# A change to a kernel

A Trainium2 kernel in raw Bass. Each change is traced through the code before it is run; then its result is given, and at the end why.

## The inputs

From the reference program:

~~~python
D_MODEL = 2048
BATCH = 1
SEQ = 256
DEPTH = 1
GRID_W = 64
CTX_LEN = 256
EPS = 1e-6
MLA_HEADS = 8
MLA_NOPE = 128
MLA_ROPE = 64
MLA_V = 128
MLA_Q_RANK = 512
MLA_KV_RANK = 512
MLA_SCALE = (MLA_NOPE + MLA_ROPE) ** -0.5
ROPE_BASE = 10000.0
NA_HEADS = 4
NA_HEAD_DIM = 128
NA_KH = 8
NA_KW = 16
NA_SCALE = NA_HEAD_DIM ** -0.5
FN_GROUPS = 4
FN_CH = 128
MLA_WIDTH = MLA_HEADS * MLA_V
NA_WIDTH = NA_HEADS * NA_HEAD_DIM
FN_WIDTH = FN_GROUPS * FN_CH
MIX_WIDTH = MLA_WIDTH + NA_WIDTH + FN_WIDTH
IN_SPLITS = (MLA_Q_RANK, MLA_KV_RANK, MLA_ROPE, NA_WIDTH, NA_WIDTH, NA_WIDTH, FN_WIDTH)
IN_COLS = sum(IN_SPLITS)
D_FF = 5632
CONV_W = 3
Q_BLOCK = 128
HEAD_DIM = 64
A_Q_HEADS = 16
A_KV_HEADS = 4
A_GROUP = A_Q_HEADS // A_KV_HEADS
WINDOW = 128
B_HEADS = 16
BLOCK = 128
D_FF_2 = ((8 * D_MODEL // 3 + 255) // 256) * 256
A_Q_W = A_Q_HEADS * HEAD_DIM
A_KV_W = A_KV_HEADS * HEAD_DIM
B_W = B_HEADS * HEAD_DIM
IN_WIDTH = sum(IN_SPLITS_2)
_drawn_inputs = setup_inputs
def setup_inputs(seed=0):
    out = dict(first_inputs(seed))
    for name, value in second_inputs(seed + 1).items():
        if name != "x":
            out[name + "_2"] = value
    return out
def setup_inputs(seed=0):
    import zlib
    import numpy as np
    out = dict(_drawn_inputs(seed))
    spreads = {}
    factors = {'g_attn': 7.577,
     'g_ffn': 3.292,
     'g_q': 8.0,
     'g_kv': 8.0,
     'na_rpb': 8.0,
     'conv_b': 4.058,
     'norm_mix_g_2': 5.144,
     'sink_logits_2': 17.777,
     'norm_ffn_g_2': 4.065,
     'norm_final_g_2': 7.653}
    for name, (base, spread) in spreads.items():
        noise = np.random.default_rng([zlib.crc32(name.encode()), seed]).standard_normal(out[name].shape)
        drawn = base * np.exp(spread * noise) if base else spread * noise
        out[name] = __import__('jax').numpy.asarray(drawn.astype(out[name].dtype))
    for name, factor in factors.items():
        out[name] = (out[name] * factor).astype(out[name].dtype)
    return out
~~~

## The kernel

This version passes the check below. Parts that the changes do not touch are left out, as marked.

~~~python
from contextlib import ExitStack
import numpy as np
import concourse.bass as bass
from concourse import mybir
F32 = mybir.dt.float32
F32R = mybir.dt.float32r
ALU = mybir.AluOpType
ACT = mybir.ActivationFunctionType
AX_X = mybir.AxisListType.X
P = 128
D = 2048
T = 256
KT = D // P
# ... lines 14 to 17 left out
LEAD = R
LAG = 2
CH = 1024
GW = 512
CPG = KT // 2
EPS = 1e-6
BIG = 1e30
MLA_H, NOPE, ROPE, VD, RANK = 8, 128, 64, 128, 512
RT = RANK // P
MLA_SCALE = (NOPE + ROPE) ** -0.5
NA_H, NA_ROWS, GRID_W, NA_KH, NA_KW = 4, 4, 64, 8, 16
NA_SCALE = 128 ** -0.5
FN_G = 4
HEADS = MLA_H + NA_H
# ... lines 32 to 38 left out
for _name, _n in (("b_first", 4 * KT), ("b_late", 4 * KT), ("g_attn", KT), ("g_ffn", KT),
                  ("g_q", RT), ("g_kv", RT), ("conv_w", 3 * 2 * FT), ("conv_b", 2 * FT),
                  ("g_final", KT), ("g_mix2", KT), ("g_ffn2", KT), ("g_final2", KT),
                  ("sink", 2 * A_H), ("eps", 1)):
# ... lines 43 to 47 left out
for _kt in range(KT):
    for _i in range(4):
        CHUNKS.append(("mod", 4 * _kt + _i))
# ... lines 51 to 57 stand in the diff
    _stage(_s, _n)
N_CHUNKS = len(CHUNKS)
AT = {q: c for c, q in enumerate(CHUNKS)}
BASE = {s: AT[(s, 0)] for s in dict.fromkeys(q[0] for q in CHUNKS)}
def mod_end(kt):
    return AT[("mod", 4 * kt + 3)]
N_EXTRA = 2 * 4 * KT
EXTRA = {AT[("kr", 1)]: 1}
for _s, _per in (("kn", 2), ("vn", 2), ("ukn", 2), ("ukv", 2), ("qn", 2), ("f", 2)):
# ... lines 67 to 79 left out
SEQ = []
for _c in range(N_CHUNKS):
    SEQ.append(("weights", _c))
    for _ in range(EXTRA.get(_c, 0)):
        SEQ.append(("extra", sum(q[0] == "extra" for q in SEQ)))
POS = {q: i for i, q in enumerate(SEQ)}
FIRST_EXTRA = {}
_n = 0
# ... lines 88 to 95 stand in the diff
               ("bra", 16), ("brb", 16), ("out2", 16), ("up2", 88), ("down2", 16)):
    SUMS[_s] = N_SUMS
    N_SUMS += _n
# ... lines 99 to 101 left out
for _s, _n in (("kva", 2), ("vb", 4)):
# ... lines 103 to 106 left out
for _i, (_s, _n) in enumerate((("ffn", KT), ("fin", KT), ("mix2", KT), ("ffn2", KT), ("fin2", KT))):
    NORM[_s] = (_t, 0, _i, _n)
    _t += 0 if _s == "fin" else _n
def host_tables():
# ... lines 111 to 116 left out
    for half, where in enumerate((pos // GRID_W, pos % GRID_W)):
# ... lines 118 to 136 left out
    dft = np.concatenate([cl[:P], cl[P:], np.cos(angc) * ortho, -np.sin(angc) * ortho], axis=1).astype(f)
# ... lines 138 to 149 left out
def two_blocks(nc, stream, cvec_d, c_bc_d, vecs_d, xc_d, x_d, rpb, w_fnet, base_tab, rope_tab, dft_tab, na_mask,
               stick_tab, dist_tab, outT):
    ctx = ExitStack()
    with ctx:
        def sem(name):
            return ctx.enter_context(nc.semaphore(name))
        top = [-(-nc.sbuf_base // 32) * 32]
        def place(name, shape, dt=F32, at=None):
            size = 4 * int(np.prod(shape[1:]))
            if at is None:
                at = top[0]
                top[0] += -(-size // 32) * 32
            assert at + size <= nc.sbuf_usable_end, (name, at + size - nc.sbuf_usable_end)
            return nc.alloc_sbuf_tensor_at(name, shape, dt, offset=at), at
        K1 = 1024
        raw, _ = place("raw", [P, RR, CH])
        hi, _ = place("hi", [P, R, CH], F32R)
        lo, _ = place("lo", [P, R, CH], F32R)
        x, home = place("x", [P, KT, T])
        tmp, tmp_at = place("tmp", [P, 4, T])
        base, _ = place("base", [P, 2 * P + 2])
        ident, ones, pick = base[:, 0:P], base[:, P:2 * P], base[0:4, 2 * P:2 * P + 2]
        vecs, _ = place("vecs", [P, NV])
        cvec, _ = place("cvec", [P, 2, KT])
        csil, _ = place("csil", [P, KT, 2])
        csplit, _ = place("csplit", [P, KT, 4], F32R)
        mrows, _ = place("mrows", [P, 2, 2 * P])
        first_mod, _ = place("first_mod", [P, KT, 4])
        first_gain, _ = place("first_gain", [P, KT, 2])
        late_part, _ = place("late_part", [P, 4 * KT, 2])
# ... lines 180 to 186 stand in the diff
        cos, sin, rot = rope[:, 0:T], rope[:, T:2 * T], rope[:, 2 * T:2 * T + P]
        top[0] += (32 - top[0]) % 128
        pair, both_at = place("pair", [P, KT, 2, T], F32R)
        reg = top[0]
        assert reg + 96 * K1 <= nc.sbuf_usable_end, reg + 96 * K1 - nc.sbuf_usable_end
        both, _ = place("both", [P, KT, 2, 2, T], F32R, both_at)
        holes, _ = place("holes", [P, 2 * KT, 2, T], F32, both_at)
        xc, _ = place("xc", [P, KT, 2, T], at=reg + 32 * K1)
        kn, _ = place("kn", [P, NA_H, 2, T], at=reg + 32 * K1)
        vn, _ = place("vn", [P, 4, GW], at=reg + 40 * K1)
        cqn, _ = place("cqn", [P, RT, 2, T], F32R, reg + 48 * K1)
        qn, _ = place("qn", [P, NA_H, T], at=reg + 48 * K1)
        f_sb, _ = place("f_sb", [P, 2, GW], at=reg + 52 * K1)
        bias, _ = place("bias", [P, NA_H, 2, T], at=reg + 56 * K1)
        ckvn, _ = place("ckvn", [P, RT, 2, 2 * T], F32R, reg + 64 * K1)
        prob, _ = place("prob", [P, 2, 2, 2 * T], at=reg + 64 * K1)
        probT, _ = place("probT", [P, 2, 4, T], at=reg + 72 * K1)
        c_bc, _ = place("c_bc", [P, D], at=reg + 80 * K1)
        qnope, _ = place("qnope", [P, MLA_H, T], at=home)
# ... lines 206 to 215 stand in the diff
        gate, _ = place("gate", [P, 4, T], at=reg + 88 * K1)
        val, _ = place("val", [P, 4, T], at=reg + 92 * K1)
        qa, _ = place("qa", [P, PAIRS, T], at=reg)
        ka, _ = place("ka", [P, 2, T], at=reg + 8 * K1)
        va, _ = place("va", [P, 2, A_KV * HD], at=reg + 10 * K1)
        qkb, _ = place("qkb", [P, 2 * PAIRS, T], at=reg + 12 * K1)
        vb, _ = place("vb", [P, 2, B_H * HD], at=reg + 28 * K1)
        gates, _ = place("gates", [P, 2 * KT, T], at=reg + 36 * K1)
        W3 = 3 * P
        sa, _ = place("sa", [P, 2, 2, W3], at=reg + 68 * K1)
        saT, _ = place("saT", [P, 2, 2, W3], at=reg + 74 * K1)
        sp_, _ = place("sp_", [P, 2, 2, W3], at=reg + 80 * K1)
        zb, _ = place("zb", [P, 3, 2, W3], at=reg + 86 * K1)
        lnb, _ = place("lnb", [P, 2, W3], at=tmp_at)
        dist, _ = place("dist", [P, 2 * P], at=reg + 95 * K1)
        stick, _ = place("stick", [P, 4 * P], at=rope_at)
        pair2, _ = place("pair2", [P, KT, 2, T], F32R, reg)
        ps = ctx.enter_context(nc.psum_tensor("ps", [P, 8, 512], F32))
# ... lines 234 to 236 left out
        def half(bank, i):
            return ps[:, bank, i * T:(i + 1) * T]
        def by_two(v):
            return v.rearrange("p (s t) -> p s t", s=2)
        def knope(h):
            return holes[:, KT + 2 * h:KT + 2 * h + 2, 1, :]
        def v_of(k, h):
            return holes[:, 4 * k + h // 2, 1, (h % 2) * VD:(h % 2 + 1) * VD]
        landed = [sem(f"landed{i}") for i in range(RR)]
        s_c, s_cbc, s_vecs, s_base, s_rope = sem("c_landed"), sem("cbc_landed"), sem("vecs_landed"), sem("base_landed"), sem("rope_landed")
        s_xc, s_dft, s_bias, s_stick, s_dist = sem("xc_landed"), sem("dft_landed"), sem("bias_landed"), sem("stick_landed"), sem("dist_landed")
        x_again, stored = sem("x_again"), sem("stored")
        hi_ready, lo_ready, weights_used, extra_used = sem("hi_ready"), sem("lo_ready"), sem("weights_used"), sem("extra_used")
        silu_c, c_ready, csplit_hi, csplit_lo = sem("silu_c"), sem("c_ready"), sem("csplit_hi"), sem("csplit_lo")
        sqx_piece, sqx_added, sqx_sum, stdx, rinvx = sem("sqx_piece"), sem("sqx_added"), sem("sqx_sum"), sem("stdx"), sem("rinvx")
# ... lines 252 to 260 left out
        uq_copied, uk_copied, v_copied = sem("uq_copied"), sem("uk_copied"), sem("v_copied")
        q_turned, q_sin, q_cos, q_roped = sem("q_turned"), sem("q_sin"), sem("q_cos"), sem("q_roped")
        qn_copied, f_copied = sem("qn_copied"), sem("f_copied")
        scores, biased, maxed, negmax = sem("scores"), sem("biased"), sem("maxed"), sem("negmax")
# ... lines 265 to 270 stand in the diff
                                                              sem("spec_copied"), sem("fn_done"))
# ... lines 272 to 293 left out
        def split_hi(e, a, b):
            for c in range(a, min(b, N_CHUNKS)):
                p = POS[("weights", c)]
                e.wait_ge(landed[p % RR], 16 * (p // RR + 1))
                if c >= R:
                    e.wait_ge(weights_used, c - R + 1)
                if CHUNKS[c][0] == "kr":
                    src = raw_of(p)[:, 0:CH // 2].rearrange("p (k n) -> p k n", n=ROPE)
                    dst = hi[:, c % R, :].rearrange("p (k j n) -> p k j n", j=2, n=ROPE)
                    e.activation(dst[:, :, 0], src, ACT.Copy)
                    e.activation(dst[:, :, 1], src, ACT.Copy).then_inc(hi_ready, 1)
                else:
                    e.activation(hi[:, c % R, :], raw_of(p), ACT.Copy).then_inc(hi_ready, 1)
        def split_lo(e, a, b):
            for c in range(a, min(b, N_CHUNKS)):
                p = POS[("weights", c)]
                e.wait_ge(hi_ready, c + 1)
                if CHUNKS[c][0] == "kr":
                    src = raw_of(p)[:, 0:CH // 2].rearrange("p (k n) -> p k n", n=ROPE)
                    dst = lo[:, c % R, :].rearrange("p (k j n) -> p k j n", j=2, n=ROPE)
                    top_ = hi[:, c % R, :].rearrange("p (k j n) -> p k j n", j=2, n=ROPE)
                    e.tensor_tensor(dst[:, :, 0], src, top_[:, :, 0].bitcast(F32), ALU.subtract)
                    e.tensor_tensor(dst[:, :, 1], src, top_[:, :, 1].bitcast(F32), ALU.subtract).then_inc(lo_ready, 1)
                else:
                    e.tensor_tensor(lo[:, c % R, :], raw_of(p), hi[:, c % R, :].bitcast(F32), ALU.subtract)\
                        .then_inc(lo_ready, 1)
                for i in range(FIRST_EXTRA[c], FIRST_EXTRA[c] + EXTRA.get(c, 0)):
                    late_dot(e, i)
# ... lines 322 to 364 left out
        def tok(tt):
            return slice(tt * P, (tt + 1) * P)
        @block.sync
        def _(e):
            e.dma_start(cvec[:], cvec_d).then_inc(s_c, 16)
            e.dma_start(base[:], base_tab).then_inc(s_base, 16)
            def load(p):
                if p >= RR:
                    kind, i = SEQ[p - RR]
                    if kind == "weights":
                        e.wait_ge(lo_ready, i + 1)
                    else:
                        e.wait_ge(extra_used, i + 1)
                if SEQ[p][0] == "weights" and CHUNKS[SEQ[p][1]][0] == "kr":
# ... lines 379 to 395 stand in the diff
                e.wait_ge(scaled, NORM["fin2"][0] + 4 * (i + 1))
# ... lines 397 to 401 left out
        def square(e, n, src, scale=None):
            if n >= 2:
                e.wait_ge(sq_added, n - 1)
            if scale is None:
                e.activation(sq_slot[:, n % 2], src, ACT.Square).then_inc(sq_piece, 1)
            else:
                e.activation(sq_slot[:, n % 2, 0], src[:, 0], ACT.Square, scale=scale[:, 0:1])
                e.activation(sq_slot[:, n % 2, 1], src[:, 1], ACT.Square, scale=scale[:, 1:2]).then_inc(sq_piece, 1)
        def add_square(e, n, acc, first, apart=1):
            e.wait_ge(sq_piece, n + 1)
            if first:
                e.tensor_copy(acc, sq_slot[:, n % 2]).then_inc(sq_added, 1)
# ... lines 414 to 439 left out
        _n = 0
        for _s in ("ffn", "mix2", "ffn2"):
# ... lines 442 to 479 left out
        def _(e):
# ... lines 481 to 490 left out
            e.tensor_tensor(sq_acc[:, 0], sq_slot[:, 0], sq_slot[:, 1], ALU.add).then_inc(c_added, 1)
            for m in range(1, RT):
                e.wait_ge(c_sq, 2 + m + 1)
                e.wait_ge(c_added, m)
                e.tensor_tensor(sq_acc[:, 1], sq_acc[:, 1], sq_slot[:, (m - 1) % 2], ALU.add).then_inc(c_added, 1)
        @block.scalar
        def _(e):
            e.wait_ge(s_c, 16)
# ... lines 499 to 505 stand in the diff
                    e.wait_ge(mod_turned, kt - 1)
                e.activation(mrows[0:4, kt % 2, :], ps[0:4, 6, 0:2 * P], ACT.Copy).then_inc(mod_rows, 1)
            def first_hi(kt):
                t = tmp[:, 2 * (kt % 2):2 * (kt % 2) + 2, :]
                e.wait_ge(xc_scaled, kt + 1)
                e.wait_ge(gain_ready, kt + 1)
                for v in range(2):
                    e.activation(t[:, v, :], t[:, v, :], ACT.Identity, bias=first_mod[:, kt, 2 + v:3 + v],
# ... lines 514 to 548 stand in the diff
            first_hi(KT - 1)
            at += 1
            to = BASE["kn"] + 2
            split_hi(e, at, to)
            at = to
            e.wait_ge(weights_used, AT[("a", KT - 1)] + 1)
            for b in range(2):
                e.activation(sq_slot[:, b], by_two(ps[:, b, :]), ACT.Square).then_inc(c_sq, 1)
# ... lines 557 to 559 left out
            for m in range(RT):
# ... lines 561 to 565 left out
                e.activation(dst, by_two(ps[:, 2 + m, :]), ACT.Square).then_inc(c_sq, 1)
                e.activation(ckvn[:, m, 0, :], ps[:, 2 + m, :], ACT.Copy, scale=vec("g_kv", m)).then_inc(ckv_hi, 1)
            def upto(a, stage, n):
                b = BASE[stage] + n + LEAD
                split_hi(e, a, b)
                return b
# ... lines 572 to 591 left out
            e.wait_ge(weights_used, BASE["vn"] + CPG)
            for tt in range(4):
                e.activation(vn[:, tt, :], ps[:, 3 + tt, :], ACT.Copy).then_inc(vn_copied, 1)
            for r in range(NA_ROWS):
                a0 = NA_KH - 1 - r
                src = rpb[:, :, a0:a0 + NA_ROWS, :].rearrange("w h a c -> w h (a c)")
                e.dma_start(bias[(r % 2) * GRID_W:(r % 2 + 1) * GRID_W, :, r // 2, :], src).then_inc(s_bias, 16)
            e.dma_start(mask[:], na_mask).then_inc(s_bias, 16)
            at = upto(at, "ukv", 2)
            for gg in range(2):
                e.wait_ge(weights_used, BASE["ukv"] + 2 * (gg + 1))
                e.wait_ge(c_rinv, 3)
                for tt in range(4):
                    bk = ((1, 2, 3, 4), (5, 6, 7, 0))[gg][tt]
                    e.activation(holes[:, 4 * tt + 2 * gg:4 * tt + 2 * gg + 2, 1, :], by_two(ps[:, bk, :]), ACT.Copy,
# ... lines 607 to 615 stand in the diff
                        e.wait_ge(flipped, n - 3)
                    src = ps[:, 3 + n % 3, :] if h < MLA_H else prob[:, h % 2, t, :]
                    e.activation(prob[:, h % 2, t, :], src, ACT.Exp, bias=small[:, 24 + n:25 + n],
# ... lines 619 to 646 stand in the diff
                    e.wait_ge(flipped, i + 1)
# ... lines 648 to 665 stand in the diff
                    if hh < MLA_H:
                        e.activation(qnope[:, hh, :], half(0, hh % 2), ACT.Copy).then_inc(o_raw, 1)
                    else:
                        e.activation(pair[:, hh, 0, :], half(0, hh % 2), ACT.Copy).then_inc(on_hi, 1)
            def onto_x(at, stage, size, squares_of):
# ... lines 671 to 673 left out
                for g in range(4):
                    to = min(b + (g + 1) * size + LEAD + CPG, end - 1)
# ... lines 676 to 822 left out
            for g in range(4):
# ... lines 824 to 826 left out
                for m in range(4):
                    t = 4 * g + m
                    e.wait_ge(merged, t + 1)
                    e.activation(pair2[:, t, 0, :], gates[:, t, :], ACT.Copy).then_inc(m_hi, 1)
# ... lines 831 to 837 left out
        def _(e):
# ... lines 839 to 845 stand in the diff
                e.wait_ge(mod_ready, kt + 1)
                e.scalar_tensor_tensor(out=first_gain[:, kt], in0=first_mod[:, kt, 0:2], scalar=1.0,
                                       in1=vec("g_attn", kt).to_broadcast([P, 2]), op0=ALU.add, op1=ALU.mult)\
                    .then_inc(gain_ready, 1)
            def first_lo(kt):
# ... lines 851 to 885 stand in the diff
            for m in range(RT):
                e.wait_ge(cq_hi, m + 1 if m % 2 else m + 2)
                e.scalar_tensor_tensor(out=cqn[:, m, 1, :], in0=half(m // 2, m % 2), scalar=vec("g_q", m),
                                       in1=cqn[:, m, 0, :].bitcast(F32), op0=ALU.mult, op1=ALU.subtract).then_inc(cq_lo, 1)
            for m in range(RT):
                e.wait_ge(ckv_hi, m + 1)
                e.scalar_tensor_tensor(out=ckvn[:, m, 1, :], in0=ps[:, 2 + m, :], scalar=vec("g_kv", m),
                                       in1=ckvn[:, m, 0, :].bitcast(F32), op0=ALU.mult, op1=ALU.subtract).then_inc(ckv_lo, 1)
            def upto(a, stage, n):
                b = BASE[stage] + n + LEAD
                split_lo(e, a, b)
                return b
# ... lines 898 to 902 left out
            e.tensor_tensor(tmp[:, 2, :], half(2, 0), sin, ALU.mult).then_inc(kr_mul, 1)
            e.wait_ge(kr_mul, 2)
            e.tensor_tensor(kre[0:64, 0, :], tmp[0:64, 1, :], tmp[0:64, 2, :], ALU.add).then_inc(kr_roped, 1)
# ... lines 906 to 944 left out
            N = 2 * HEADS
            for n in range(N + 2):
                h, t = n // 2, n % 2
                if n < N:
                    e.wait_ge(scores, n + 1)
                    bk = ps[:, 3 + n % 3, :]
                    if h >= MLA_H:
# ... lines 952 to 959 left out
                        e.wait_ge(biased, 2 * (n - 2 * MLA_H + 1))
# ... lines 961 to 963 left out
                    e.wait_ge(maxed, n + 1)
# ... lines 965 to 977 stand in the diff
                    v = bias[:, n - 2].rearrange("p t (a c) -> p (t a) c", c=GRID_W)
                    e.tensor_tensor(v, v, mask[:].unsqueeze(1).to_broadcast([P, 2 * NA_ROWS, GRID_W]), ALU.add)\
                        .then_inc(bias_masked, 1)
                if n < N:
                    e.wait_ge(exps, n + 1)
                    e.reciprocal(small[:, 72 + n:73 + n], small[:, 48 + n:49 + n]).then_inc(recips, 1)
# ... lines 984 to 1006 stand in the diff
                    .then_inc(sums_ready, 1)
            def add_onto_x(t, src, gt):
                g = 1.0 if gt is None else late[:, gt + t:gt + t + 1]
                e.scalar_tensor_tensor(out=x[:, t, :], in0=src, scalar=g, in1=x[:, t, :], op0=ALU.mult, op1=ALU.add)\
# ... lines 1011 to 1014 left out
            def squared(name):
                def add(g):
# ... lines 1017 to 1019 left out
            def onto_x(at, stage, size, gt, end, squared_):
                b = BASE[stage]
                for g in range(4):
                    to = min(b + (g + 1) * size + LEAD, end - 1)
# ... lines 1024 to 1038 left out
            for g in range(4):
                to = min(b + (g + 1) * CPG + LEAD, end - 1)
# ... lines 1041 to 1278 left out
        def _(e):
# ... lines 1280 to 1307 left out
            def first(kt):
# ... lines 1309 to 1318 left out
                r.then_inc(weights_used, 1)
            def rotary(i):
# ... lines 1321 to 1323 left out
                    e.wait_ge(mod_rows, KT)
# ... lines 1325 to 1340 stand in the diff
            first(KT - 2)
# ... lines 1342 to 1442 left out
            def score(n):
                h, q, out = n // 2, tok(n % 2), ps[:, 3 + n % 3, :]
                if n < 3:
                    e.wait_ge(v_copied, (3, 4, 5)[n])
                elif n - 3 < 2 * MLA_H:
                    e.wait_ge(exps, n - 2)
                else:
                    e.wait_ge(biased, 2 * (n - 3 - 2 * MLA_H + 1))
                if h < MLA_H:
                    if n == 0:
                        e.wait_ge(q_roped, 2)
                        e.wait_ge(uk_copied, MLA_H)
# ... lines 1455 to 1458 left out
                else:
                    if n == 2 * MLA_H:
                        e.wait_ge(qn_copied, 2)
                    g = h - MLA_H
                    m = e.matmul(out, qn[:, g, q], kn[:, g].rearrange("p s t -> p (s t)"), start=True, stop=True)
# ... lines 1464 to 1476 stand in the diff
                if h == 0:
                    e.wait_ge(v_copied, 8)
                elif h <= MLA_H:
                    e.wait_ge(o_raw, h)
                else:
                    e.wait_ge(on_lo, h - MLA_H)
                for k in range(4):
                    v = v_of(k, h) if h < MLA_H else vn[:, k, tok(h - MLA_H)]
                    m = e.matmul(half(0, h % 2), v, probT[:, h % 2, k, :], start=(k == 0), stop=(k == 3))
                m.then_inc(mixed, 1)
            def qn_chunk(i):
# ... lines 1488 to 1494 stand in the diff
                                 split_view(lo, c, 2, GW)[:, k, tok(m)])
                r.then_inc(weights_used, 1)
            def f_chunk(i):
# ... lines 1498 to 1504 stand in the diff
                        r = tokens(e, ps[:, 1 + tt, :], split_view(hi, c, 2, GW)[:, k], split_view(lo, c, 2, GW)[:, k],
# ... lines 1506 to 1546 stand in the diff
                                  i == 0 and k == 0 and m % 2 == 0, i == CPG - 1 and k == 1)
# ... lines 1548 to 1576 stand in the diff
                        r = features(e, banks[m], whi[:, m * P:(m + 1) * P], wlo[:, m * P:(m + 1) * P], act(kt), first_, last)
# ... lines 1578 to 1585 left out
            e.wait_ge(exps, N)
            e.wait_ge(flips_copied, N)
# ... lines 1588 to 1804 left out
def lay_stream(g):
# ... lines 1806 to 1809 left out
    def rows(w, k0, n, *cols):
        r = np.concatenate([w[k0 * P:(k0 + n) * P, a:b] for a, b in cols], axis=1)
        return r.reshape(n, P, -1).transpose(1, 0, 2).reshape(P, -1)
# ... lines 1813 to 1830 left out
        elif s in ("qn", "kn", "vn", "f"):
# ... lines 1832 to 1843 left out
        elif s in ("up", "up2"):
# ... lines 1845 to 1847 left out
        elif s in ("down", "down2"):
# ... lines 1849 to 1851 left out
        elif s in ("kva", "qkb", "vb", "gates"):
            out[p] = plain(w_in2, i, CPG, {"kva": 1024, "qkb": 1536, "vb": 3584, "gates": 4608}[s])
        elif s in ("bra", "brb"):
# ... lines 1855 to 1858 left out
def lay_out(inputs):
# ... lines 1860 to 1884 left out
    out = dict(
        stream=lay_stream(g), cvec=np.stack([cols(g["c"]), cols(g["c_ctx"])], axis=1),
        c_bc=np.broadcast_to(g["c"].reshape(1, D), (P, D)), vecs=vecs,
        xc=np.stack([tiles(g["x"]), tiles(g["ctx"])], axis=2), x=tiles(g["x"]), rpb=toeplitz(g["na_rpb"][0]),
        w_fnet=g["w_fnet"][0])
# ... lines 1890 to 1905 left out
~~~

## The check

Each version is built for the chip and then run in the instruction-level simulator with its race detector on. The run must end, and the outputs must be finite and agree with the reference within bounds. A version can fail by a data race, a semaphore race, a deadlock, NaN or inf, wrong values, a read of memory that it has not written, or a refusal by the build. The simulator fills memory that was never written with NaN and refuses most reads of bytes that still belong to an earlier tile. The race detector takes semaphore waits and drains, with what follows from them, as order. Queue order serves between TensorE's matmuls and transposes, except in the row-tile case below; on another engine it does not order a compute instruction's write after an earlier compute instruction's read, whatever the distance. It also counts as data races, when nothing orders them, two engines on one PSUM bank and 32-partition quadrant, reads included; two matmuls from different row tiles of one tiling mode into one bank and quadrant; and two Pool instructions in which different Q7 cores both read or both write the same 16 partitions, the cores being counted from each operand's start partition. A wait on an engine's compute instruction covers its earlier compute instructions. Most reads of SBUF or PSUM bytes last written under another tensor's name are refused, padding included.

## Change 1, to the kernel above

~~~diff
--- before.py
+++ after.py
@@ -51,7 +51,7 @@
     if LAG <= _kt:
         CHUNKS.append(("a", _kt - LAG))
 CHUNKS += [("a", KT - 2), ("kr", 0), ("a", KT - 1), ("kr", 1)]
-for _s, _n in (("kn", CPG), ("vn", CPG), ("uqn", 4), ("uqr", 2), ("ukn", 4), ("ukv", 4), ("qn", CPG), ("f", CPG),
+for _s, _n in (("kn", CPG), ("vn", CPG), ("uqn", 4), ("uqr", 2), ("ukn", 4), ("ukv", 4), ("f", CPG), ("qn", CPG),
                ("out", 4 * CPG), ("up", 22 * CPG), ("down", 2 * FT),
                ("qa", 2 * CPG), ("kva", CPG), ("qkb", 4 * CPG), ("vb", 2 * CPG), ("gates", 8 * CPG),
                ("bra", 16), ("brb", 16), ("out2", 4 * CPG), ("up2", 22 * CPG), ("down2", 2 * FT)):
@@ -88,8 +88,11 @@
 for _c in range(N_CHUNKS):
     FIRST_EXTRA[_c] = _n
     _n += EXTRA.get(_c, 0)
-OUT_K = [0, 1, 2, 3, 6, 7, 4, 5]
+OUT_K = [0, 2, 1, 3, 6, 7, 4, 5]
 TURN = 2 * CPG
+OUT_STEP = {16: 0, 17: 1, 18: 2, 19: 3, 20: 4, 21: 5, 24: 6}
+OM_STEP = {16: (0, 2), 18: (1, 3)}
+OM_ORDER = {0: 1, 2: 2, 1: 3, 3: 4}
 SUMS = {}
 N_SUMS = 0
 for _s, _n in (("out", 8), ("up", 88), ("down", 16), ("qa", 8), ("kva", 2), ("qkb", 16),
@@ -180,7 +183,7 @@
         late, _ = place("late", [P, 4 * KT])
         ffn_gain, _ = place("ffn_gain", [P, KT])
         mask, _ = place("mask", [P, GRID_W])
-        std, _ = place("std", [P, T])
+        std, std_at = place("std", [P, T])
         rinv, _ = place("rinv", [P, 2, T])
         small, _ = place("small", [P, 8 * 24])
         rope, rope_at = place("rope", [P, 2 * T + P])
@@ -206,10 +209,12 @@
         qrope, _ = place("qrope", [P, MLA_H // 2, T], at=home + 8 * K1)
         kre, _ = place("kre", [P, 2, T], at=home + 12 * K1)
         kro, _ = place("kro", [P, 2, T], at=home + 14 * K1)
-        dft, _ = place("dft", [P, 4 * T + 2 * P], at=reg)
-        wfn, _ = place("wfn", [P, FN_G, P], at=reg + 5 * K1)
-        uv, _ = place("uv", [P, FN_G, 2 * T], at=reg + 7 * K1)
-        spec, _ = place("spec", [P, FN_G, T], at=reg + 15 * K1)
+        dft, _ = place("dft", [P, 4 * T], at=tmp_at)
+        dft_c, _ = place("dft_c", [P, 2 * P], at=std_at)
+        wfn, _ = place("wfn", [P, FN_G, P], at=rope_at)
+        uv, _ = place("uv", [P, FN_G, 2 * T], at=reg + 88 * K1)
+        spec, _ = place("spec", [P, FN_G, T], at=reg + 52 * K1)
+        of_raw, _ = place("of_raw", [P, FN_G, T], at=reg + 88 * K1)
         hid, _ = place("hid", [P, FT, 2, T], F32R, reg)
         sq_acc, _ = place("sq_acc", [P, 2, 2, T], at=reg + 88 * K1)
         sq_slot, _ = place("sq_slot", [P, 2, 2, T], at=reg + 92 * K1)
@@ -265,6 +270,7 @@
         exps, recips, probs = sem("exps"), sem("recips"), sem("probs")
         flipped, flips_copied, mixed = sem("flipped"), sem("flips_copied"), sem("mixed")
         bias_masked = sem("bias_masked")
+        fn_copied = sem("fn_copied")
         o_raw, om_hi, om_lo, on_hi, on_lo, of_hi, of_lo = (sem("o_raw"), sem("om_hi"), sem("om_lo"), sem("on_hi"),
                                                            sem("on_lo"), sem("of_hi"), sem("of_lo"))
         uv_done, uv_copied, spec_done, spec_copied, fn_done = (sem("uv_done"), sem("uv_copied"), sem("spec_done"),
@@ -379,17 +385,16 @@
                     e.dma_start(raw_of(p)[:, 0:CH // 2], stream[p, :, 0:CH // 2]).then_inc(landed[p % RR], 16)
                 else:
                     e.dma_start(raw_of(p), stream[p]).then_inc(landed[p % RR], 16)
+            for i in range(4):
+                e.dma_start(xc[:, 4 * i:4 * i + 4], xc_d[:, 4 * i:4 * i + 4]).then_inc(s_xc, 16)
             for p in range(4):
                 load(p)
             e.dma_start(vecs[:], vecs_d).then_inc(s_vecs, 16)
-            for i in range(4):
-                e.dma_start(xc[:, 4 * i:4 * i + 4], xc_d[:, 4 * i:4 * i + 4]).then_inc(s_xc, 16)
-                load(4 + i)
-            for p in range(8, 24):
+            for p in range(4, 48):
                 load(p)
             e.dma_start(c_bc[:], c_bc_d).then_inc(s_cbc, 16)
             e.dma_start(rope[:], rope_tab).then_inc(s_rope, 16)
-            for p in range(24, len(SEQ)):
+            for p in range(48, len(SEQ)):
                 load(p)
             ov = outT.rearrange("(t p) n -> p t n", p=P)
             for i in range(4):
@@ -499,7 +504,6 @@
             e.activation(csil[:], cvec[:].rearrange("p v t -> p t v"), ACT.Silu).then_inc(silu_c, 1)
             e.wait_ge(silu_c, 1)
             e.activation(csplit[:, :, 0:2], csil[:], ACT.Copy).then_inc(csplit_hi, 1)
-            split_hi(e, 0, 4)
             def rows(kt):
                 e.wait_ge(weights_used, mod_end(kt) + 1)
                 if kt >= 2:
@@ -514,35 +518,25 @@
                                  scale=first_gain[:, kt, v:v + 1]).then_inc(xc_mod, 1)
                 e.wait_ge(xc_mod, 2 * kt + 2)
                 e.activation(both[:, kt, 0], t, ACT.Copy).then_inc(xc_hi, 1)
-            for i in range(4):
-                if i < 3:
-                    split_hi(e, 4 + i, 5 + i)
-                else:
-                    rows(0)
-                    split_hi(e, 7, 8)
-                e.wait_ge(s_xc, 16 * (i + 1))
-                for kt in range(4 * i, 4 * i + 4):
-                    if kt >= 2:
-                        e.wait_ge(sqx_added, kt - 1)
-                    e.activation(sq_slot[:, kt % 2], xc[:, kt], ACT.Square).then_inc(sqx_piece, 1)
-            split_hi(e, 8, 11)
-            rows(1)
-            split_hi(e, 11, 12)
+            for kt in range(KT):
+                e.wait_ge(s_xc, 16 * (kt // 4 + 1))
+                if kt >= 2:
+                    e.wait_ge(sqx_added, kt - 1)
+                e.activation(sq_slot[:, kt % 2], xc[:, kt], ACT.Square).then_inc(sqx_piece, 1)
+            split_hi(e, 0, 2)
             e.wait_ge(s_vecs, 16)
             e.wait_ge(sqx_sum, 1)
             e.activation(rinv[:].rearrange("p s t -> p (s t)"), ps[:, 5, :], ACT.Sqrt, bias=vec("eps"), scale=1.0 / D)\
                 .then_inc(stdx, 1)
-            split_hi(e, 12, 13)
-            first_hi(0)
-            at = 13
-            for kt in range(2, KT):
-                to = mod_end(kt) + 3
+            at = 2
+            for kt in range(KT):
+                to = mod_end(kt) + 4
                 split_hi(e, at, to)
-                first_hi(kt - 1)
-                split_hi(e, to, to + 1)
+                at = to
                 rows(kt)
-                at = to + 1
-                if kt == 6:
+                if kt:
+                    first_hi(kt - 1)
+                if kt == 11:
                     e.wait_ge(s_cbc, 16)
                     e.activation(c_bc[:], c_bc[:], ACT.Silu).then_inc(c_ready, 1)
             split_hi(e, at, at + 1)
@@ -607,9 +601,18 @@
                                  scale=small[:, 160 + tt:161 + tt]).then_inc(v_copied, 1)
                 if gg == 0:
                     at = upto(at, "ukv", 4)
+            e.wait_ge(uq_copied, 6)
+            e.dma_start(dft_c[:], dft_tab[:, 4 * T:4 * T + 2 * P]).then_inc(s_dft, 16)
+            e.wait_ge(q_roped, 2)
+            e.dma_start(dft[:], dft_tab[:, 0:4 * T]).then_inc(s_dft, 16)
+            e.dma_start(wfn[:], w_fnet.rearrange("g c d -> c g d")).then_inc(s_dft, 16)
             N = 2 * HEADS
             for n in range(N + 2):
                 h, t = n // 2, n % 2
+                if n == 2 * CPG:
+                    e.wait_ge(weights_used, BASE["qn"] + CPG)
+                    e.activation(qn[:, 0:2, :], by_two(ps[:, 1, :]), ACT.Copy).then_inc(qn_copied, 1)
+                    e.activation(qn[:, 2:4, :], by_two(ps[:, 2, :]), ACT.Copy).then_inc(qn_copied, 1)
                 if n < N:
                     e.wait_ge(negmax, n + 1)
                     if n >= 4:
@@ -619,28 +622,35 @@
                                  scale=MLA_SCALE if h < MLA_H else 1.0,
                                  accum_out=small[:, 48 + n:49 + n]).then_inc(exps, 1)
                 if n < CPG:
-                    at = upto(at, "qn", n + 1)
+                    at = upto(at, "f", n + 1)
                 elif n < 2 * CPG:
                     if n == CPG:
-                        e.wait_ge(weights_used, BASE["qn"] + CPG)
-                        e.activation(qn[:, 0:2, :], by_two(ps[:, 1, :]), ACT.Copy).then_inc(qn_copied, 1)
-                        e.activation(qn[:, 2:4, :], by_two(ps[:, 2, :]), ACT.Copy).then_inc(qn_copied, 1)
-                    at = upto(at, "f", n - CPG + 1)
-                elif n == 2 * CPG:
-                    e.wait_ge(weights_used, BASE["f"] + CPG)
-                    for tt in range(2):
-                        e.activation(f_sb[:, tt, :], ps[:, 1 + tt, :], ACT.Copy).then_inc(f_copied, 1)
-                    e.wait_ge(scores, 2 * MLA_H)
-                    e.dma_start(dft[:], dft_tab).then_inc(s_dft, 16)
-                    e.dma_start(wfn[:], w_fnet.rearrange("g c d -> c g d")).then_inc(s_dft, 16)
-                elif n in (18, 19):
-                    for g in (2 * (n - 18), 2 * (n - 18) + 1):
-                        e.wait_ge(uv_done, g + 1)
-                        e.activation(uv[:, g, :], ps[:, 1 + g % 2, :], ACT.Copy).then_inc(uv_copied, 1)
-                if n in (22, 23):
-                    for g in (2 * (n - 22), 2 * (n - 22) + 1):
-                        e.wait_ge(fn_done, g + 1)
-                        e.activation(pair[:, HEADS + g, 0, :], half(1 + g % 2, 0), ACT.Copy).then_inc(of_hi, 1)
+                        e.wait_ge(weights_used, BASE["f"] + CPG)
+                        for tt in range(2):
+                            e.activation(f_sb[:, tt, :], ps[:, 1 + tt, :], ACT.Copy).then_inc(f_copied, 1)
+                    at = upto(at, "qn", n - CPG + 1)
+                elif n in OUT_STEP:
+                    at = upto(at, "out", OUT_STEP[n] + 1)
+                if n in (9, 10, 11, 12):
+                    e.wait_ge(uv_done, n - 8)
+                    e.activation(uv[:, n - 9, :], ps[:, 7, :], ACT.Copy).then_inc(uv_copied, 1)
+                if n in (15, 16):
+                    e.wait_ge(fn_done, n - 14)
+                    e.activation(of_raw[:, 2 * (n - 15):2 * (n - 15) + 2, :], by_two(ps[:, 7, :]), ACT.Copy)\
+                        .then_inc(fn_copied, 1)
+                if n in OM_STEP:
+                    for c in OM_STEP[n]:
+                        if c % 2:
+                            e.wait_ge(mixed, MLA_H)
+                        e.wait_ge(o_raw, 2 * c + 2)
+                        e.activation(pair[:, 2 * c:2 * c + 2, 0, :], qnope[:, 2 * c:2 * c + 2, :], ACT.Copy).then_inc(om_hi, 1)
+                if n in (18, 19):
+                    c = 2 * (n - 18)
+                    e.wait_ge(fn_copied, 2)
+                    e.activation(pair[:, HEADS + c:HEADS + c + 2, 0, :], of_raw[:, c:c + 2, :], ACT.Copy).then_inc(of_hi, 1)
+                if n == 21:
+                    e.wait_ge(om_lo, 4)
+                    e.dma_start(x[:], x_d).then_inc(x_again, 16)
                 if 1 <= n <= N:
                     i = n - 1
                     hh = i // 2
@@ -648,18 +658,7 @@
                     if hh >= 2:
                         e.wait_ge(mixed, hh - 1)
                     e.activation(probT[:, hh % 2, :, (i % 2) * P:(i % 2 + 1) * P],
-                                 ps[:, 6 + i % 2, :].rearrange("p (k q) -> p k q", k=4), ACT.Copy)\
-                        .then_inc(flips_copied, 1)
-                if n in (18, 19, 20, 21):
-                    c = n - 18
-                    e.wait_ge(mixed, MLA_H)
-                    e.wait_ge(o_raw, 2 * c + 2)
-                    e.activation(pair[:, 2 * c:2 * c + 2, 0, :], qnope[:, 2 * c:2 * c + 2, :], ACT.Copy).then_inc(om_hi, 1)
-                if n == 23:
-                    e.wait_ge(om_lo, 4)
-                    e.dma_start(x[:], x_d).then_inc(x_again, 16)
-                if n >= N:
-                    at = upto(at, "out", n - N + 1)
+                                 ps[:, 6, :].rearrange("p (k q) -> p k q", k=4), ACT.Copy).then_inc(flips_copied, 1)
                 if n >= 3 and n % 2:
                     hh = (n - 3) // 2
                     e.wait_ge(mixed, hh + 1)
@@ -839,7 +838,6 @@
             e.wait_ge(csplit_hi, 1)
             e.tensor_tensor(csplit[:, :, 2:4], csil[:], csplit[:, :, 0:2].bitcast(F32), ALU.subtract)\
                 .then_inc(csplit_lo, 1)
-            split_lo(e, 0, 4)
             def modulation(kt):
                 e.wait_ge(mod_turned, kt + 1)
                 e.tensor_tensor(first_mod[:, kt], ps[:, 7, 0:4], vec("b_first", 4 * kt, 4), ALU.add).then_inc(mod_ready, 1)
@@ -851,35 +849,27 @@
                 e.wait_ge(xc_hi, kt + 1)
                 e.tensor_tensor(both[:, kt, 1], tmp[:, 2 * (kt % 2):2 * (kt % 2) + 2, :], both[:, kt, 0].bitcast(F32),
                                 ALU.subtract).then_inc(xc_lo, 1)
-            for i in range(4):
-                split_lo(e, 4 + i, 5 + i)
-                for kt in range(4 * i, 4 * i + 4):
-                    e.wait_ge(sqx_piece, kt + 1)
-                    if kt == 0:
-                        e.tensor_copy(sq_acc[:, 0], sq_slot[:, 0]).then_inc(sqx_added, 1)
-                    else:
-                        e.wait_ge(sqx_added, kt)
-                        e.tensor_tensor(sq_acc[:, 0], sq_acc[:, 0], sq_slot[:, kt % 2], ALU.add).then_inc(sqx_added, 1)
-            split_lo(e, 8, 9)
-            e.wait_ge(s_vecs, 16)
-            modulation(0)
-            split_lo(e, 9, 12)
+            for kt in range(KT):
+                e.wait_ge(sqx_piece, kt + 1)
+                if kt == 0:
+                    e.tensor_copy(sq_acc[:, 0], sq_slot[:, 0]).then_inc(sqx_added, 1)
+                else:
+                    e.wait_ge(sqx_added, kt)
+                    e.tensor_tensor(sq_acc[:, 0], sq_acc[:, 0], sq_slot[:, kt % 2], ALU.add).then_inc(sqx_added, 1)
+            split_lo(e, 0, 2)
             e.wait_ge(stdx, 1)
             e.reciprocal(rinv[:], rinv[:]).then_inc(rinvx, 1)
-            split_lo(e, 12, 13)
-            first_lo(0)
-            at = 13
-            for kt in range(2, KT):
-                to = max(at, mod_end(kt) + 2)
-                split_lo(e, at, to)
+            split_lo(e, 2, 4)
+            e.wait_ge(s_vecs, 16)
+            at = 4
+            for kt in range(1, KT):
+                split_lo(e, at, mod_end(kt) + 2)
                 modulation(kt - 1)
-                split_lo(e, to, mod_end(kt) + 4)
+                at = mod_end(kt) + 5
+                split_lo(e, mod_end(kt) + 2, at)
                 first_lo(kt - 1)
-                at = mod_end(kt) + 4
-            split_lo(e, at, at + 1)
             modulation(KT - 1)
             first_lo(KT - 1)
-            at += 1
             to = BASE["kn"] + 2
             split_lo(e, at, to)
             at = to
@@ -965,13 +955,11 @@
                     e.tensor_scalar(small[:, 24 + n:25 + n], small[:, n:n + 1],
                                     -(MLA_SCALE if h < MLA_H else 1.0), None, ALU.mult).then_inc(negmax, 1)
                 if 1 <= n <= CPG:
-                    at = upto(at, "qn", n)
+                    at = upto(at, "f", n)
                 elif CPG < n <= 2 * CPG:
-                    at = upto(at, "f", n - CPG)
-                elif n in (20, 21):
-                    for g in (2 * (n - 20), 2 * (n - 20) + 1):
-                        e.wait_ge(spec_done, g + 1)
-                        e.tensor_copy(spec[:, g, :], half(1 + g % 2, 0)).then_inc(spec_copied, 1)
+                    at = upto(at, "qn", n - CPG)
+                elif n - 1 in OUT_STEP:
+                    at = upto(at, "out", OUT_STEP[n - 1] + 1)
                 if n in (2, 3, 4, 5):
                     if n == 2:
                         e.wait_ge(s_bias, 16 * (NA_ROWS + 1))
@@ -984,23 +972,24 @@
                     e.wait_ge(recips, n + 1)
                     pb = prob[:, h % 2, t, :]
                     e.tensor_scalar(pb, pb, small[:, 72 + n:73 + n], None, ALU.mult).then_inc(probs, 1)
-                if n in (18, 19, 20, 21):
-                    c = n - 18
-                    e.wait_ge(om_hi, c + 1)
-                    e.tensor_tensor(pair[:, 2 * c:2 * c + 2, 1, :], qnope[:, 2 * c:2 * c + 2, :],
-                                    pair[:, 2 * c:2 * c + 2, 0, :].bitcast(F32), ALU.subtract).then_inc(om_lo, 1)
-                if n in (22, 23):
-                    for g in (2 * (n - 22), 2 * (n - 22) + 1):
-                        e.wait_ge(of_hi, g + 1)
-                        e.tensor_tensor(pair[:, HEADS + g, 1, :], half(1 + g % 2, 0),
-                                        pair[:, HEADS + g, 0, :].bitcast(F32), ALU.subtract).then_inc(of_lo, 1)
+                if n in (13, 14):
+                    e.wait_ge(spec_done, n - 12)
+                    e.tensor_copy(spec[:, 2 * (n - 13):2 * (n - 13) + 2, :], by_two(ps[:, 7, :])).then_inc(spec_copied, 1)
+                if n in OM_STEP:
+                    for c in OM_STEP[n]:
+                        e.wait_ge(om_hi, OM_ORDER[c])
+                        e.tensor_tensor(pair[:, 2 * c:2 * c + 2, 1, :], qnope[:, 2 * c:2 * c + 2, :],
+                                        pair[:, 2 * c:2 * c + 2, 0, :].bitcast(F32), ALU.subtract).then_inc(om_lo, 1)
+                if n in (18, 19):
+                    c = 2 * (n - 18)
+                    e.wait_ge(of_hi, n - 17)
+                    e.tensor_tensor(pair[:, HEADS + c:HEADS + c + 2, 1, :], of_raw[:, c:c + 2, :],
+                                    pair[:, HEADS + c:HEADS + c + 2, 0, :].bitcast(F32), ALU.subtract).then_inc(of_lo, 1)
                 if n >= 2 * MLA_H + 3 and n % 2:
                     hh = (n - 3) // 2
                     e.wait_ge(on_hi, hh - MLA_H + 1)
                     e.tensor_tensor(pair[:, hh, 1, :], half(0, hh % 2), pair[:, hh, 0, :].bitcast(F32), ALU.subtract)\
                         .then_inc(on_lo, 1)
-                if n >= N:
-                    at = upto(at, "out", n - N + 1)
             late_bias(e, "gt1")
             def sum_out(bank, out):
                 e.tensor_reduce(out, ps[:, bank, :].rearrange("p (s t) -> p t s", s=2), AX_X, ALU.add)\
@@ -1325,16 +1314,14 @@
                 for k in range(8):
                     r = in_both(8 * i + k, 6, split_view(hi, c, 8, P)[:, k], split_view(lo, c, 8, P)[:, k])
                 r.then_inc(weights_used, 1)
+            e.wait_ge(sqx_added, KT)
+            e.matmul(ps[:, 5, :], ones, sq_acc[:, 0].rearrange("p v t -> p (v t)"), start=True, stop=True).then_inc(sqx_sum, 1)
             mod_half(0, 0)
             mod_half(0, 1)
             for kt in range(1, KT):
                 mod_half(kt, 0)
                 turn_mod(kt - 1)
                 mod_half(kt, 1)
-                if kt == 1:
-                    e.wait_ge(sqx_added, KT)
-                    e.matmul(ps[:, 5, :], ones, sq_acc[:, 0].rearrange("p v t -> p (v t)"), start=True, stop=True)\
-                        .then_inc(sqx_sum, 1)
                 if kt >= LAG:
                     first(kt - LAG)
             turn_mod(KT - 1)
@@ -1464,13 +1451,12 @@
                 m.then_inc(scores, 1)
             def flip(i):
                 e.wait_ge(probs, i + 1)
-                if i < 2:
-                    e.wait_ge(v_copied, 6 + i)
+                if i == 0:
+                    e.wait_ge(v_copied, 6)
                 else:
-                    e.wait_ge(flips_copied, i - 1)
+                    e.wait_ge(flips_copied, i)
                 for k in range(4):
-                    m = e.transpose(ps[:, 6 + i % 2, k * P:(k + 1) * P], prob[:, (i // 2) % 2, i % 2, k * P:(k + 1) * P],
-                                    ident)
+                    m = e.transpose(ps[:, 6, k * P:(k + 1) * P], prob[:, (i // 2) % 2, i % 2, k * P:(k + 1) * P], ident)
                 m.then_inc(flipped, 1)
             def mix(h):
                 e.wait_ge(flips_copied, 2 * h + 2)
@@ -1488,7 +1474,7 @@
                 c = BASE["qn"] + i
                 e.wait_ge(lo_ready, c + 1)
                 if i == 0:
-                    e.wait_ge(v_copied, 2)
+                    e.wait_ge(f_copied, 2)
                 for k in range(2):
                     for m in range(4):
                         r = in_x(2 * i + k, 1 + m // 2, m % 2, split_view(hi, c, 2, GW)[:, k, tok(m)],
@@ -1498,7 +1484,7 @@
                 c = BASE["f"] + i
                 e.wait_ge(lo_ready, c + 1)
                 if i == 0:
-                    e.wait_ge(qn_copied, 2)
+                    e.wait_ge(v_copied, 2)
                 for k in range(2):
                     kt = 2 * i + k
                     for tt in range(2):
@@ -1506,41 +1492,45 @@
                                    both[:, kt, 0, 0, tok(tt)], both[:, kt, 1, 0, tok(tt)], kt == 0, kt == KT - 1)
                 r.then_inc(weights_used, 1)
             def fourier_tokens(g):
-                if g < 2:
+                if g == 0:
                     e.wait_ge(f_copied, 2)
-                    e.wait_ge(s_dft, 32)
+                    e.wait_ge(s_dft, 48)
+                    e.wait_ge(v_copied, 7)
                 else:
-                    e.wait_ge(uv_copied, g - 1)
+                    e.wait_ge(uv_copied, g)
                 for tt in range(2):
-                    m = e.matmul(ps[:, 1 + g % 2, :], f_sb[:, tt, tok(g)], dft[:, 2 * T * tt:2 * T * (tt + 1)],
+                    m = e.matmul(ps[:, 7, :], f_sb[:, tt, tok(g)], dft[:, 2 * T * tt:2 * T * (tt + 1)],
                                  start=(tt == 0), stop=(tt == 1))
                 m.then_inc(uv_done, 1)
-            def fourier_channels(g):
-                e.wait_ge(uv_copied, 3 + g if g < 2 else 4)
-                if g >= 2:
-                    e.wait_ge(spec_copied, g - 1)
-                for s in range(2):
-                    m = e.matmul(half(1 + g % 2, 0), dft[:, 4 * T + s * P:4 * T + (s + 1) * P], uv[:, g, s * T:(s + 1) * T],
-                                 start=(s == 0), stop=(s == 1))
+            def fourier_channels(a):
+                if a == 0:
+                    e.wait_ge(uv_copied, FN_G)
+                else:
+                    e.wait_ge(spec_copied, 1)
+                for i in range(2):
+                    for s in range(2):
+                        m = e.matmul(half(7, i), dft_c[:, s * P:(s + 1) * P], uv[:, 2 * a + i, s * T:(s + 1) * T],
+                                     start=(s == 0), stop=(s == 1))
                 m.then_inc(spec_done, 1)
-            def fourier_weights(g):
-                e.wait_ge(spec_copied, 3 + g if g < 2 else 4)
-                if g >= 2:
-                    e.wait_ge(of_lo, g - 1)
-                e.matmul(half(1 + g % 2, 0), wfn[:, g, :], spec[:, g, :], start=True, stop=True).then_inc(fn_done, 1)
+            def fourier_weights(a):
+                if a == 0:
+                    e.wait_ge(spec_copied, 2)
+                else:
+                    e.wait_ge(fn_copied, 1)
+                for i in range(2):
+                    m = e.matmul(half(7, i), wfn[:, 2 * a + i, :], spec[:, 2 * a + i, :], start=True, stop=True)
+                m.then_inc(fn_done, 1)
             def out_chunk(i):
                 c = BASE["out"] + i
                 e.wait_ge(lo_ready, c + 1)
-                if i == 0:
-                    e.wait_ge(of_lo, FN_G)
                 for k in range(2):
                     kt = 2 * OUT_K[i] + k
                     if kt < MLA_H:
-                        e.wait_ge(om_lo, kt // 2 + 1)
+                        e.wait_ge(om_lo, OM_ORDER[kt // 2])
                     elif kt < HEADS:
                         e.wait_ge(on_lo, kt - MLA_H + 1)
                     else:
-                        e.wait_ge(of_lo, kt - HEADS + 1)
+                        e.wait_ge(of_lo, (kt - HEADS) // 2 + 1)
                     for m in range(4):
                         r = three(e, half(1 + m // 2, m % 2), split_view(hi, c, 2, GW)[:, k, tok(m)],
                                   split_view(lo, c, 2, GW)[:, k, tok(m)], pair[:, kt, 0], pair[:, kt, 1],
@@ -1548,29 +1538,27 @@
                 r.then_inc(weights_used, 1)
             N = 2 * HEADS
             for n in range(N + 2):
+                if n == 2 * CPG:
+                    fourier_weights(1)
                 if n < N:
                     score(n)
                 if n < CPG:
-                    qn_chunk(n)
+                    f_chunk(n)
                 elif n < 2 * CPG:
-                    f_chunk(n - CPG)
-                elif n in (17, 18):
-                    fourier_tokens(2 * (n - 17))
-                    fourier_tokens(2 * (n - 17) + 1)
-                elif n in (19, 20):
-                    fourier_channels(2 * (n - 19))
-                    fourier_channels(2 * (n - 19) + 1)
-                elif n in (21, 22):
-                    fourier_weights(2 * (n - 21))
-                    fourier_weights(2 * (n - 21) + 1)
-                elif n >= 23:
-                    out_chunk(n - 23)
+                    qn_chunk(n - CPG)
+                elif n in OUT_STEP:
+                    out_chunk(OUT_STEP[n])
+                if n in (9, 10, 11, 12):
+                    fourier_tokens(n - 9)
+                if n in (13, 14):
+                    fourier_channels(n - 13)
+                if n == 15:
+                    fourier_weights(0)
                 if 1 <= n <= N:
                     flip(n - 1)
                 if n >= 3 and n % 2:
                     mix((n - 3) // 2)
-            for i in range(3, CPG):
-                out_chunk(i)
+            out_chunk(CPG - 1)
             def wide(banks, act, n=4):
                 def jobs(kt, whi, wlo, first_, last):
                     for m in range(n):
~~~

### Trace

**Step 1. Hunks in order.**
- CHUNKS: `f` is now before `qn`.
- Tables: `OUT_K` permuted; `OUT_STEP`, `OM_STEP`, `OM_ORDER` added.
- Placement: `dft` moves to `tmp_at`, `dft_c` to `std_at`, `wfn` to `rope_at`, `uv` and `of_raw` to reg+88K, `spec` to reg+52K. New semaphore `fn_copied`.
- Sync: `xc` loads first; `c_bc` and `rope` after load 47.
- Scalar start: squares first, then splits to `mod_end(kt) + 4`, `rows(kt)`, `first_hi(kt - 1)`.
- Scalar attention: table DMAs early; `f` before `qn`; Fourier copies from bank 7 at n=9..16; out splits from n=16; `om_hi` at 16 and 18; `of_hi` at 18, 19; flips from bank 6.
- Vector: matching start and attention changes.
- Tensor: square sum first; flips in bank 6; Fourier in bank 7; `out_chunk` from n=16.

**Step 2. Do the new placements fit their hosts?** `dft` is 4·256·4 = 4096 B, equal to `tmp`. `dft_c` is 1024 B, equal to `std`. `wfn` is 2048 B inside the 2560 B of `rope`. `uv` is 8 KiB, from 88 to 96K. `spec` covers 52 to 56K, exactly `f_sb`. None of them reaches `prob` or `probT` (64 to 80K).

**Step 3. First stage, can it stall?** At kt=0 scalar splits chunks 2..6, then `rows(0)` waits for `weights_used` 4. Vector has split 0..3, so that is met. At kt=1, `mod_end(1)` is 7: scalar splits to 11, and vector splits to 9, then does `modulation(0)`, then splits up to 12, where chunk 11 needs scalar's kt=2 trip. Scalar gets there through `first_hi(0)`, whose `gain_ready` 1 comes from `modulation(0)`, already issued. `first_lo(0)` then waits on `xc_hi` 1, already given. A middle trip, kt=8, has the same shape. At kt=15 vector needs the hi part of chunk `mod_end(15) + 4`; scalar gives it by `split_hi(e, at, at + 1)` before `first_hi(KT - 1)`. Both engines then continue from `mod_end + 5`, so removing vector's `at += 1` is consistent. The `xc_scaled` producer is left out. No cycle appears in the printed lines.

**Step 4. The early table DMAs.** `dft_c` over `std` waits for `uq_copied` 6; `dft` and `wfn` over `tmp` and `rope` wait for `q_roped` 2, which follows the rotary products and turns. Some readers of `tmp` and `std` are on left-out lines. The consumer waits `s_dft` 48, the full count of three DMAs, so a partial count cannot pass, in line with the Trainium skill's page on DMA ("Why a DMA increments its semaphore by 16").

**Step 5. Banks 6 and 7.** `v_copied` counts 5, 6, 7, 8 for banks 5, 6, 7, 0. `flip(0)` waits 6 for bank 6 and `fourier_tokens(0)` waits 7 for bank 7; both match. `flip(i)` waits `flips_copied` i, so bank 6 is drained before each reuse. `fourier_tokens(g)` waits `uv_copied` g. `fourier_channels(0)` waits 4; `(1)` waits `spec_copied` 1. `fourier_weights(0)` waits `spec_copied` 2; `(1)` waits `fn_copied` 1, given at scalar n=15. The chain holds.

**Step 6. Lifetimes of `spec` and `of_raw`.** `spec` replaces `f_sb` only after `spec_done`, which follows `uv_copied` 4, hence every read of `f_sb`. `of_raw` replaces `uv` after `fn_done` 1, which follows `spec_copied` 2 and so both channel groups. These hold.

**Step 7. `om` writes into `pair` against V.** `pair[kt, 1]` shares bytes with `holes[kt, 1]`, and `v_of(k, h)` is row 4k + h//2. Even c covers rows 0, 1 and 4, 5: heads 0..3. Scalar at n=15 has waited `mixed` 7 for `o_raw`, so heads 0..6 are done before `om_hi` at n=16. Odd c covers heads 4..7 and waits `mixed` 8. `of_hi` at n=18 comes after that same wait. `pair[kt, 0]` covers x parts read by the `f` and `qn` chunks; scalar waits `BASE["qn"] + CPG` at n=16. No overwrite hazard is found here.

**Step 8. Can the ring advance at n=16?** After n=15, `upto(at, "qn", 8)` has left `at` = BASE["qn"] + 8 + LEAD = BASE["out"] + R, since `LEAD = R` and `out` follows `qn`. At n=16 scalar runs, after the exp, `at = upto(at, "out", OUT_STEP[n] + 1)` with `OUT_STEP[16] = 0`. So `split_hi` covers exactly c = BASE["out"] + R. Its line is `e.wait_ge(weights_used, c - R + 1)`, which is `weights_used` ≥ BASE["out"] + 1. That value exists only once `out_chunk(0)` has finished, because every chunk increments once, in order, and all of `qn` gives only BASE["out"].

**Step 9. What does `out_chunk(0)` need?** Tensor at n=16 issues `fourier_weights(1)`, `score(16)`, then `out_chunk(0)`. With `OUT_K[0] = 0`, kt is 0 and the wait is `e.wait_ge(om_lo, OM_ORDER[0])`, that is `om_lo` ≥ 1. Vector gives it at n=16 under `if n in OM_STEP`, after `e.wait_ge(om_hi, 1)`. The only producer of `om_hi` is scalar's `if n in OM_STEP` block. For n=16 this stands after the `elif n in OUT_STEP` branch in the same trip, behind the wait of step 8. No earlier trip has an `OM_STEP` entry.

**Step 10. Is there a way out?** The cycle is scalar (`weights_used`) → tensor (`om_lo`) → vector (`om_hi`) → scalar. It does not depend on R, because `LEAD` cancels it. Scalar's instructions stay in program order on its queue, so `om_hi` cannot pass the blocked split. The old code issued `om_hi` at n=18..21 and the first out split only at n=24, after `out_chunk(0)`'s inputs. Earlier work does reach this point: `score(16)` waits `qn_copied` 2, given at the start of scalar n=16, and `exps` 14. Vector supplies `negmax` 17, so the exp before the split runs. Its lo splits at n=16 stop at BASE["out"] + R, already given by scalar. The stop is therefore reached on every schedule.

**Step 11. Weighing.** The Fourier chain and the overlays close on the printed waits; some early readers of `tmp` and `std` are unseen and leave a small chance of a race met earlier. The three-engine cycle at n=16 is certain from printed lines. The forecast is a hang: scalar waits for `out_chunk(0)`, which waits for the split of `qnope` that scalar has not yet issued.

Verdict before the run: it deadlocks (chance of passing: 3 in 100).

### Result

The version failed with a semaphore race.

~~~text
SemaphoreRace: Activation (I-2214) waits for semaphore $111 xc_landed >= 16, which can be met by SP (I-118) (incremented it to 16) and also by SP (I-121) (incremented it to 64): on hardware the wait may pass after either.
~~~

## Trying a fix

Activation's I-2214 waits `xc_landed` >= 16, the first trip of `e.wait_ge(s_xc, 16 * (kt // 4 + 1))`. SP issues four `xc` pieces back to back, each adding 16: I-118 brings the count to 16, I-121 to 64. A DMA spreads over engines that are not ordered, so shares of later pieces can fill a count of 16 while part of piece 0 is missing. The change's scalar start, which now runs the squares and their `s_xc` waits before any `split_hi`, set it off. The thresholds 16, 32 and 48 all have the slip; 64 leaves no uncounted increment. Waiting for 64 keeps `xc` first and needs no new semaphore. `s_dft` 48 already is a full count. Trace steps 8 to 10 also hold: the `out` split precedes `om_hi` at n=16, and at n=18 for `om_lo` 3, so the `om_hi` block moves ahead of the split.

~~~diff
--- before.py
+++ after.py
@@ -520,5 +520,5 @@
                 e.activation(both[:, kt, 0], t, ACT.Copy).then_inc(xc_hi, 1)
             for kt in range(KT):
-                e.wait_ge(s_xc, 16 * (kt // 4 + 1))
+                e.wait_ge(s_xc, 64)
                 if kt >= 2:
                     e.wait_ge(sqx_added, kt - 1)
@@ -622,4 +622,10 @@
                                  scale=MLA_SCALE if h < MLA_H else 1.0,
                                  accum_out=small[:, 48 + n:49 + n]).then_inc(exps, 1)
+                if n in OM_STEP:
+                    for c in OM_STEP[n]:
+                        if c % 2:
+                            e.wait_ge(mixed, MLA_H)
+                        e.wait_ge(o_raw, 2 * c + 2)
+                        e.activation(pair[:, 2 * c:2 * c + 2, 0, :], qnope[:, 2 * c:2 * c + 2, :], ACT.Copy).then_inc(om_hi, 1)
                 if n < CPG:
                     at = upto(at, "f", n + 1)
@@ -639,10 +645,4 @@
                     e.activation(of_raw[:, 2 * (n - 15):2 * (n - 15) + 2, :], by_two(ps[:, 7, :]), ACT.Copy)\
                         .then_inc(fn_copied, 1)
-                if n in OM_STEP:
-                    for c in OM_STEP[n]:
-                        if c % 2:
-                            e.wait_ge(mixed, MLA_H)
-                        e.wait_ge(o_raw, 2 * c + 2)
-                        e.activation(pair[:, 2 * c:2 * c + 2, 0, :], qnope[:, 2 * c:2 * c + 2, :], ACT.Copy).then_inc(om_hi, 1)
                 if n in (18, 19):
                     c = 2 * (n - 18)
~~~

All four `xc` increments are counted before the first square, so nothing uncounted can meet the wait. At n=16 `om_hi` needs only `o_raw` 6, where 7 is given; at n=18 it needs `mixed` 8, which follows `flips_copied` 16 from n=16. `om_lo` then releases `out_chunk(0)` and `out_chunk(2)`, and the splits pass. Hidden risks remain in left-out lines: readers of `tmp`, `std` and `base`. A pass is somewhat more likely than not. Chance of passing: 60 in 100.

The patched version passed the check.

The check accepts the two repairs together; no run tested the `om_hi` move alone or showed its hang, and the patched version was not run on a chip. The `xc` repair cures the race with more order than needed: the first square needs only piece 0, so the overlap of early squares with later pieces is given up. Four semaphores, one per piece, would keep it. `xc` still loads first.

## Why change 1 failed

A wait for at least a count of DMA increments, unless the engine's earlier waits already show that count reached, is safe only if each increment that it does not count is ordered after the wait, or after the increments that it does count. The later `xc` pieces are ordered after neither. The Trainium skill's DMA page states the hazard: two DMAs in flight on one semaphore can fill the count before the first has landed.

In the passing kernel each `xc` wait followed `split_hi(e, 4 + i, 5 + i)`, or `split_hi(e, 7, 8)` for the last piece, which waits on a stream load issued after `xc` DMA i. By the DMA page each engine's increment lands only after that engine's earlier writes, and the stream load and `xc` DMA i both spread 128 partitions over the same 16 engines, so that wait likely protected it. The change moved those splits behind the squares and issues the `xc` pieces back to back. The DMA page also says that completion is not FIFO per issuing engine, so on a chip the order of issue alone, without a wait for the full count of a later DMA on the same 16 engines, would not give that protection.

On a chip. A chip could be harmed, by the skill page: `ACT.Square` could read parts of `xc` that have not landed (not run).

The trace in hindsight. Step 3 went wrong. It treated the first stage only as a question of stalling and never quoted `e.wait_ge(s_xc, 16 * (kt // 4 + 1))`, although step 1 had noted that the `xc` loads now come first. It did not ask what order was lost with `split_hi(e, 0, 4)` and `split_hi(e, 4 + i, 5 + i)`. Step 4 applied the very rule to `s_dft`, where waiting for the full 48 is sound, but did not carry it to `s_xc`.

The cycle of steps 8 to 10 recounts correctly. No run reported it, since the race came first. The patched version does not have it: the `OM_STEP` block now stands before the splits. Step 11 forecast the hang, which is not the failure that the run reported, because the race at the start had gone unseen.

To carry over. When a change groups DMAs that share one semaphore or removes waits ahead of their consumer, list every wait below the full total and ask whether a later DMA's increments could meet it.
